# A change to a kernel

A Trainium2 kernel in raw Bass. Each change is traced through the code before it is run; then its result is given, and at the end why.

## The inputs

From the reference program:

~~~python
D_MODEL = 1024
BATCH = 1
SEQ = 512
DEPTH = 1
D_MIX = D_MODEL
D_LRU = D_MIX // 2
LRU_HEADS = 8
LRU_HEAD_DIM = D_LRU // LRU_HEADS
CONV_WIDTH = 4
LRU_C = 8.0
D_FOURIER = D_MIX - D_LRU
FOURIER_GROUPS = 4
FOURIER_GROUP_DIM = D_FOURIER // FOURIER_GROUPS
D_IN_PROJ = 2 * D_LRU + D_FOURIER
N_EXPERTS = 16
CAPACITY_FACTOR = 2
D_FF_EXPERT = 2 * D_MODEL
EPS = 1e-6
CHUNK = 64
LEFT_CHUNKS = 8
BAND_CHUNKS = LEFT_CHUNKS + 1
BAND = BAND_CHUNKS * CHUNK
N_HEADS = 8
HEAD_DIM = 64
ATTN_WIDTH = N_HEADS * HEAD_DIM
MAX_REL = 128
N_REL = CHUNK + MAX_REL
ATTN_SCALE = 1.0 / math.sqrt(HEAD_DIM)
NEG_INF = -1e30
SSM_WIDTH = 512
SSM_GROUP = 16
SSM_GROUPS = SSM_WIDTH // SSM_GROUP
SSM_STATE = 64
DT_MIN = 0.001
DT_MAX = 0.1
NORM_EPS = 1e-6
IN_COLS = 4 * ATTN_WIDTH + 2 * SSM_WIDTH + 2 * D_MODEL
SPLITS = list(np.cumsum([ATTN_WIDTH, ATTN_WIDTH, ATTN_WIDTH, ATTN_WIDTH, SSM_WIDTH, SSM_WIDTH, D_MODEL])[:])
_drawn_inputs = setup_inputs
def setup_inputs(seed=0):
    out = dict(first_inputs(seed))
    for name, value in second_inputs(seed + 1).items():
        if name != "x":
            out[name + "_2"] = value
    return out
def setup_inputs(seed=0):
    import zlib
    import numpy as np
    out = dict(_drawn_inputs(seed))
    spreads = {}
    factors = {'norm1_g': 3.136,
     'conv_b': 2.914,
     'lru_ba_f': 8.0,
     'lru_bx_f': 8.0,
     'lru_ba_b': 8.0,
     'lru_bx_b': 8.0,
     'norm2_g': 3.665,
     'normf_g': 2.712,
     'norm_gain_2': 8.0,
     'rel_bias_2': 8.0,
     'ssm_a_re_2': 64.0,
     'ssm_a_im_2': 64.0,
     'ssm_log_dt_2': 64.0,
     'ssm_b_re_2': 64.0,
     'ssm_b_im_2': 64.0,
     'ssm_c_re_2': 64.0,
     'ssm_c_im_2': 64.0,
     'b_glu_2': 53.947,
     'gate_bias_2': 40.359,
     'final_gain_2': 7.792}
    for name, (base, spread) in spreads.items():
        noise = np.random.default_rng([zlib.crc32(name.encode()), seed]).standard_normal(out[name].shape)
        drawn = base * np.exp(spread * noise) if base else spread * noise
        out[name] = __import__('jax').numpy.asarray(drawn.astype(out[name].dtype))
    for name, factor in factors.items():
        out[name] = (out[name] * factor).astype(out[name].dtype)
    return out
~~~

## The kernel

This version passes the check below. Parts that the changes do not touch are left out, as marked.

~~~python
from contextlib import ExitStack
import numpy as np
import concourse.bass as bass
from concourse import mybir
f32, f32r = mybir.dt.float32, mybir.dt.float32r
ALU = mybir.AluOpType
ACT = mybir.ActivationFunctionType
AX = mybir.AxisListType.X
P = 128
S = 512
D = 1024
TT = S // P
KT = D // P
# ... lines 14 to 17 left out
NE = 16
CAP = 2 * S // NE
# ... lines 20 to 41 left out
UNIT = 2048
RING = 12
# ... lines 44 to 46 left out
E_UNITS = 12
WIDE_RING = RING // 2
EARLY = 3
MOE_RING = WIDE_RING + EARLY
TURN = 3
FIRST = (0, 1, 3, 2, 4, 5)
# ... lines 53 to 56 left out
MOE_END = B1_UNITS + NE * E_UNITS
# ... lines 58 to 66 left out
HALF = S // 2
# ... lines 68 to 70 left out
class Jobs:
    def __init__(self, bank_full, unit_used):
        self.bank_full, self.unit_used = bank_full, unit_used
        self.uses, self.told, self.of, self.turn = [0] * 8, [0] * 8, {}, 0
    def add(self, name, bank=None, unit=None):
# ... lines 76 to 87 left out
    def before(self, name):
        return self.of[name][1]
    def end(self, name):
        return self.of[name][2]
def build(nc, x, cols_d, cst_d, wbd_d, w_in, dft_s, w_out, w_gate, w_up, w_down, gf_d, w_in2, relp,
          bc_d, w_glu, w_ao, w_so, w_out2, gfin_d, out, u_dram, y_dram, x_dram, l_dram):
    with ExitStack() as ctx:
        base = (nc.sbuf_base + 31) // 32 * 32
        ends = {}
# ... lines 97 to 106 left out
        def area_r(name, off, *shape):
            return area(name, off, *shape, dtype=f32r)
        def flat(v):
            return v.rearrange("p a b -> p (a b)")
# ... lines 111 to 113 left out
        xres = area("xres", RING * UNIT, TT, D)
# ... lines 115 to 118 left out
        added, turned_rows = nrm, xres
# ... lines 120 to 123 left out
        stat = area("stat", ends["cst"], 64)
# ... lines 125 to 127 left out
        slot_row = area("slot_row", ends["kneg"], 1, dtype=mybir.dt.uint32)
        Z = ends["slot_row"]
        ident, dft, slotrow = cst[:, 0:P], cst[:, P:3 * P], cst[:, 3 * P:3 * P + CAP]
        group_of = cst[:, 3 * P + CAP:NCST]
        def col(name, i=0, n=1):
            return cols[:, COL[name] + i:COL[name] + i + n]
# ... lines 134 to 148 left out
        aff = area("aff", Z, TT, NE + 2)
        posT = area("posT", ends["aff"], TT, NE + 2)
        sel = area("sel", ends["posT"], TT, CAP)
        gsel = area("gsel", ends["sel"], TT, 2, CAP)
        gselT = area("gselT", ends["gsel"], TT, P)
        xinT = area("xinT", ends["gselT"], KT, CAP)
        xg = area("xg", ends["xinT"], 512)
        th = area("th", ends["xg"], 2, 512)
        act = area("act", ends["th"], 2, 512)
        actT = area("actT", ends["act"], KT, P)
        eo = area("eo", ends["actT"], 512)
        score = area("score", ends["xg"], S, parts=NE)
        top = area("top", ends["score"], 8, parts=NE)
        taken = area("taken", ends["top"], S, parts=NE)
        rank = area("rank", ends["taken"], S, parts=NE)
        ones = area("ones", ends["rank"], S, parts=NE)
        logT = area("logT", ends["xinT"], P)
        assert ends["ones"] <= ends["eo"]
# ... lines 167 to 172 stand in the diff
        qT = area("qT", 0 * UNIT, CT, S)
        kT = area("kT", 1 * UNIT, CT, S)
        v_s = area("v_s", 2 * UNIT, TT, LRU)
        zaT = area("zaT", 3 * UNIT, CT, S)
        zsT = area("zsT", 11 * UNIT, CT, S)
        gaT = area("gaT", 6 * UNIT, KT, S)
        assert ends["gaT"] <= RING * UNIT
        hi_b2 = [ring_r[s] for s in B2_HI]
        att_a = area("att_a", ends["xres"], 10 * P)
# ... lines 182 to 220 left out
        yT = qT
# ... lines 222 to 228 left out
        bank = [ctx.enter_context(nc.psum_tensor(f"bank{b}", [P, 512], f32)) for b in range(8)]
        def sem(name):
            return ctx.enter_context(nc.semaphore(name))
        ring_full = [sem(f"ring_full{s}") for s in range(RING)]
        moe_full = [sem(f"moe_full{s}") for s in range(MOE_RING)]
        extra_full = sem("extra_full")
        unit_used = sem("unit_used")
        w_hi, w_lo = sem("w_hi"), sem("w_lo")
        hi_ready, lo_ready = sem("hi_ready"), sem("lo_ready")
        x_saved, x_back = sem("x_saved"), sem("x_back")
        bank_full = [sem(f"bank_full{b}") for b in range(8)]
        bank_read = [sem(f"bank_read{b}") for b in range(8)]
        x_in = [sem(f"x_in{t}") for t in range(TT)]
        cols_in, cst_in, gf_in, rel_in = sem("cols_in"), sem("cst_in"), sem("gf_in"), sem("rel_in")
        bc_in, gfin_in = sem("bc_in"), sem("gfin_in")
        dve_step, act_step, pool_step = sem("dve_step"), sem("act_step"), sem("pool_step")
        square_sum, root_mean, normed = sem("square_sum"), sem("root_mean"), sem("normed")
        folded = sem("folded")
        pad_zero, halves, lam_ln, k_ready = (
            sem("pad_zero"), sem("halves"), sem("lam_ln"), sem("k_ready"))
        swap_in, decay_ready, gate_squared = sem("swap_in"), sem("decay_ready"), sem("gate_squared")
        conv_ready, acts_ready, m2_ready, root_ready, lru_done = (
            sem("conv_ready"), sem("acts_ready"), sem("m2_ready"), sem("root_ready"), sem("lru_done"))
        gelu_in, gelu_tanh, gt_free = sem("gelu_in"), sem("gelu_tanh"), sem("gt_free")
        soft_in, aff_ready, pos_ready = (
            sem("soft_in"), sem("aff_ready"), sem("pos_ready"))
        nearly, sel_ready, gsel_ready, tanh_ready, act_ready = (
            sem("nearly"), sem("sel_ready"), sem("gsel_ready"), sem("tanh_ready"), sem("act_ready"))
        u_out, u_in, y_out, y_in = sem("u_out"), sem("u_in"), sem("y_out"), sem("y_in")
        l_out, toep_in = sem("l_out"), sem("toep_in")
        prep_in, prep_exp, prep_sin, sin_arg = (
            sem("prep_in"), sem("prep_exp"), sem("prep_sin"), sem("sin_arg"))
        wext_ready, wc_ready, pw_ready, states_ready = (
            sem("wext_ready"), sem("wc_ready"), sem("pw_ready"), sem("states_ready"))
        bbd_ready, ygelu_in, ytanh, y_ready = (
            sem("bbd_ready"), sem("ygelu_in"), sem("ytanh"), sem("y_ready"))
        max_ready, exp_ready, prob_ready = sem("max_ready"), sem("exp_ready"), sem("prob_ready")
        th_ready, glu_ready, merged = sem("th_ready"), sem("glu_ready"), sem("merged")
        between, final_ready, stored = sem("between"), sem("final_ready"), sem("stored")
        x_sums, gained, gained_sums = sem("x_sums"), sem("gained"), sem("gained_sums")
# ... lines 269 to 277 stand in the diff
        order_b1 = [("in", 0), ("in", 1), ("in", 2), ("in", 3), ("lru", 0), ("in", 4), ("in", 5), ("lru", 1), ("in", 6),
                    ("in", 7), ("lru", 2), ("in", 8)] + [("four", c) for c in range(2)] + [("mid", 0)] + [
            ("in", 9), ("in", 10), ("lru", 3)] + [("mix", g) for g in range(CT)] + [("in", 11)]
        W_LRU, W_DFT = 5, 6
        jobs.turn = 0
        in_units = (0, 1, 2, 3, 4, 7)
        for what, n in order_b1:
            if what == "in":
                jobs.add(f"in{n}", unit=in_units[n // 2] if n % 2 else None)
            elif what == "four":
                for half in range(2):
                    jobs.add(f"four{n}_{half}")
            elif what == "lru":
                for i in range(4):
                    jobs.add(f"lru{n}_{i}", unit=W_LRU if (n, i) == (CT - 1, 3) else None)
            elif what == "mid":
# ... lines 294 to 303 left out
        jobs.add("logits", jobs.bank("out1"))
        jobs.add("scoreT", 2)
        jobs.add("posT", 3)
        jobs.uses[0] += 2
        jobs.told[0] += 2
        moe_uses, moe_told = list(jobs.uses), list(jobs.told)
# ... lines 310 to 317 stand in the diff
            jobs.told[b] += LAST * EF[b] + LF[b]
        for k in range(KT):
            jobs.add(f"yT{k}", k)
        Y_ORDER = (0, 4, 1, 5, 2, 6, 3, 7)
        M = MOE_END
        jobs.turn = 0
# ... lines 324 to 331 left out
        SCORE_AT = {t: (b, sum((q + 1) * P for _, q in tiles[:n])) for b, tiles in enumerate(SCORE_TILES)
                    for n, t in enumerate(tiles)}
# ... lines 334 to 369 left out
        def was_read(eng, name):
            eng.wait_ge(bank_read[jobs.bank(name)], jobs.before(name) + 1)
        def read(name, ins):
            ins.then_inc(bank_read[jobs.bank(name)], 1)
        def slot_of(unit):
            return unit % RING if unit < MOE_END else B2_SLOTS[unit - MOE_END]
        moe_ring = [wide[s] for s in FIRST] + early
        def place(n):
            return n if n < MOE_RING else n - 1
# ... lines 379 to 425 left out
        def _(sp):
            def load(unit, src, inner):
                s = slot_of(unit)
                if unit >= MOE_END:
# ... lines 430 to 432 left out
                    sp.wait_ge(unit_used, last + 1)
                    if v == SLOT8_BACK:
                        sp.wait_ge(*jobs.end(f"pv{PAIRS - 1}"))
                elif unit >= RING:
                    sp.wait_ge(unit_used, unit - RING + 1)
                sp.dma_start(view(unit, inner), src).then_inc(ring_full[s], 16)
            for t in range(TT):
                sp.dma_start(xres[:, t, :], x[t * P:(t + 1) * P, :]).then_inc(x_in[t], 16)
            w_in_k = w_in.rearrange("(k p) n -> p k n", p=P)
            for i, c in enumerate((0, 1, 4, 5, 2, 3)):
                load(in_units[i], w_in_k[:, :, 256 * c:256 * c + 256], 256)
                if i == 1:
                    load(W_LRU, wbd_d.rearrange("p (k n) -> p k n", n=P), P)
            sp.dma_start(ring[W_DFT][:, 0:NDFT], dft_s).then_inc(ring_full[W_DFT], 16)
            w_out_m = w_out.rearrange("(m p) n -> p m n", p=P)
            for u, m in enumerate((4, 6, 0, 2)):
                if u >= 2:
# ... lines 450 to 462 stand in the diff
                    s = FIRST[n]
                    sp.wait_ge(unit_used, (6, 9, 9, 7, 9, B1_UNITS - 1)[s] + 1)
                elif n == WIDE_RING:
                    sp.wait_ge(unit_used, B1_UNITS)
                elif n == WIDE_RING + 1:
                    sp.wait_ge(*jobs.end("logitT"))
                elif n == MOE_RING:
                    sp.wait_ge(square_sum, 2 * TT)
                elif n > MOE_RING:
                    sp.wait_ge(unit_used, B1_UNITS + place(n) - MOE_RING + 1)
                if n == MOE_RING:
# ... lines 474 to 486 stand in the diff
                load(MOE_END + u, w2[:, :, 256 * c:256 * c + 256], 256)
                if u == RING2 - 1:
                    for t in range(TT):
                        sp.wait_ge(between, t + 1)
                        sp.dma_start(x_dram[t * P:(t + 1) * P, :], added[:, t, :]).then_inc(x_saved, 16)
            sp.wait_ge(x_saved, 16 * TT)
            sp.wait_ge(slot_x2_out, 16)
            sp.wait_ge(*jobs.end(f"pv{PAIRS - 1}"))
            sp.dma_start(added, x_dram.rearrange("(t p) n -> p t n", p=P)).then_inc(x_back, 16)
            k_ao, k_glu, k_so = (w.rearrange("(k p) n -> p k n", p=P) for w in (w_ao, w_glu, w_so))
            for u, (k_w, c) in enumerate(((k_ao, 0), (k_glu, 512), (k_glu, 0), (k_ao, 512), (k_so, 0), (k_so, 512))):
                load(MOE_END + 20 + u, k_w[:, :, c:c + 512], 512)
            for i in range(4):
                load(MOE_END + 26 + i, w_out2.rearrange("(m p) n -> p m n", p=P)[:, 2 * i:2 * i + 2, :], D)
            for o in range(2 * TT):
                t, h = o // 2, slice(o % 2 * 512, o % 2 * 512 + 512)
                sp.wait_ge(final_ready, o + 1)
                sp.dma_start(out[t * P:(t + 1) * P, h], added[:, t, h]).then_inc(stored, 16)
            sp.wait_ge(stored, 16 * 2 * TT)
        @block.tensor
        def _(pe):
            def start(name, **kw):
                b = jobs.bank(name)
                if jobs.before(name):
                    pe.wait_ge(bank_read[b], jobs.before(name))
                return bank[b]
            def finish(name, ins):
                who, _ = jobs.end(name)
                ins.then_inc(who, 1)
# ... lines 516 to 583 left out
            def out_project(prefix, rows, unit0, ms, rows_ready, router=False):
                for u, m0 in enumerate(ms):
# ... lines 586 to 601 left out
                    if not tail:
                        last.then_inc(unit_used, 1)
            pe.wait_ge(cst_in, 16)
            transposes("xT", 0, nrm)
            for what, n in order_b1:
# ... lines 607 to 614 left out
                elif what == "four":
                    if n == 0:
                        pe.wait_ge(folded, 2)
                    for part in range(2):
                        b = start(f"four{n}_{part}")
                        rows = (fold, mixT[:, CT:2 * CT, 0:HALF])[part]
# ... lines 621 to 672 left out
            finish("logits", pe.transpose(b[:, 0:P], logT, ident))
            pe.wait_ge(aff_ready, 1)
            b = start("scoreT")
            for t in range(TT):
                last = pe.transpose(b[0:NE, t * P:(t + 1) * P], aff[:, t, 0:NE], ident)
            finish("scoreT", last)
            pe.wait_ge(nearly, 1)
            busy(3)
            pe.wait_ge(pos_ready, 1)
            b = start("posT")
            for t in range(TT):
# ... lines 684 to 695 stand in the diff
                for k in ks:
                    b = start(f"yT{k}")
                    for t in range(TT):
                        pe.matmul(b[:, t * P:(t + 1) * P], turned_rows[:, t, k * P:(k + 1) * P], ident,
                                  is_transpose=True, start=(t == 0), stop=False)
            def gathered_transposes():
                for j in range(4):
                    last = pe.transpose(bank[0][:, j * P:(j + 1) * P],
                                        xg[:, 2 * P * (j // 2) + j % 2:2 * P * (j // 2 + 1):2], ident)
                last.then_inc(bank_full[0], 1)
            def expert(e, turn, r, final=False):
                first = turn is None
                def bank_free(b, n):
                    pe.wait_ge(bank_read[b], e * EU[b] + (moe_uses[b] + n))
                def arrived(m):
                    if first and m == MOE_RING:
                        pe.wait_ge(extra_full, 16)
                        return extra
                    n = place(m if first else (r + 1) * E_UNITS + m)
                    loads = 16 * (n // MOE_RING + 1)
                    pe.wait_ge(moe_full[n % MOE_RING], loads if first else turn * (16 * TURN * E_UNITS // MOE_RING) + loads)
                    return moe_ring[n % MOE_RING]
                bank_free(0, 0 if first else -1)
                for b in range(1, 5):
                    bank_free(b, 0)
                for m in range(KT):
                    w = arrived(m).rearrange("p (i n) -> p i n", i=2)
                    for i in range(2):
                        k = 2 * (m // 2) + i
                        for q in range(4):
                            o = 64 * (q % 2)
# ... lines 727 to 744 stand in the diff
                pe.wait_ge(gsel_ready, e + 1)
                bank_free(1, 1)
# ... lines 747 to 784 stand in the diff
                bank_free(1, 2)
                bank_free(7, 1)
                for o, b in enumerate(SCATTER):
                    t, n = o // 2, o % 2
                    bank_free(b, EU[b] - 1)
                    pe.matmul(bank[b][:, :], gselT[64 * n:64 * n + 64, t, :], eo[64 * n:64 * n + 64, :],
                              start=True, stop=True).then_inc(bank_full[b], 1)
            pe.wait_ge(sel_ready, 1)
            pe.wait_ge(bank_read[0], moe_uses[0] - 2)
            gather()
            pe.wait_ge(bank_read[0], moe_uses[0] - 1)
            gathered_transposes()
            expert(0, None, 0)
            TURNS = NE // TURN - 1
            with pe.Fori(0, TURNS) as i:
                for r in range(TURN):
# ... lines 801 to 919 left out
            for u, (what, n0) in enumerate(last_units):
                tile, rows = operands[what]
# ... lines 922 to 926 left out
        def _(act_e):
# ... lines 928 to 934 left out
            def squares(n0, first=None):
                for t in range(TT):
                    if first is not None:
                        first(t)
                    act_e.activation(nrm[:, t, :], xres[:, t, :], ACT.Square,
                                     accum_out=stat[:, n0 + t:n0 + t + 1]).then_inc(square_sum, 1)
# ... lines 941 to 947 left out
            def weights_hi(unit):
                loaded(act_e, unit)
                if unit in (8, 9):
                    act_e.wait_ge(unit_used, unit - 3)
                elif unit == 10:
                    act_e.wait_ge(gt_free, CT)
                elif unit in in_units[2:]:
                    act_e.wait_ge(unit_used, in_units[in_units.index(unit) - 2] + 1)
                elif unit in (M, M + 1):
                    s = B2_HI[unit - M]
                    act_e.wait_ge(unit_used, last_of[s // 2] + 1)
                elif unit > M:
                    act_e.wait_ge(unit_used, unit - 1)
                act_e.activation(hi_of(unit), used(unit, ring[slot_of(unit)]), ACT.Copy).then_inc(w_hi, 1)
            def tile_hi(dst, src, **kw):
                act_e.activation(dst, src, ACT.Copy, **kw).then_inc(hi_ready, 1)
# ... lines 964 to 974 left out
            def gates(c):
                if c == 0:
                    act_e.wait_ge(k_ready, 1)
                for d in range(2):
# ... lines 979 to 993 left out
                    act_e.activation(tile[:, 0, :], tile[:, 2, :], ACT.Square).then_inc(acts_ready, 1)
# ... lines 995 to 1003 left out
            def gelu_tanhs(c):
                act_e.wait_ge(gelu_in, c + 1)
                act_e.activation(lrux[:, c, 0:S], lrux[:, c, 0:S], ACT.Tanh, scale=GELU_C * GELU_A).then_inc(gelu_tanh, 1)
            def gate_out(c):
# ... lines 1008 to 1010 left out
                act_e.activation(lrux[:, c, 0:S], mixT[:, c, :], ACT.Square).then_inc(gate_squared, 1)
# ... lines 1012 to 1058 left out
            for t in range(TT):
                was_read(act_e, f"out{2 * t + 1}")
                act_e.activation(nrm[:, t, :], xres[:, t, :], ACT.Square,
                                 accum_out=stat[:, 8 + t:9 + t]).then_inc(square_sum, 1)
# ... lines 1063 to 1068 left out
            for t in range(TT):
                last = act_e.activation(aff[:, t, 0:NE], bank[jobs.bank("logits")][:, 32 * t:32 * t + NE], ACT.Exp,
                                        scale=stat[:, 12 + t:13 + t], bias=stat[:, 16 + t:17 + t],
                                        accum_out=stat[:, 20 + t:21 + t])
# ... lines 1073 to 1075 left out
            read("posT", act_e.activation(posT[:, :, 0:NE], bank[jobs.bank("posT")][:, 0:TT * NE].rearrange("p (t e) -> p t e", t=TT),
                                          ACT.Copy))
            act_e.wait_ge(bank_full[0], moe_told[0] - 1)
            act_e.activation(xg, bank[0][:, :], ACT.Copy).then_inc(bank_read[0], 1)
            def expert(e, final=False):
                def filled(b, n):
                    act_e.wait_ge(bank_full[b], e * EF[b] + (moe_told[b] + n + 1))
                if final:
                    for t in range(TT):
                        b = SCATTER[2 * t + 1]
                        act_e.wait_ge(bank_read[b], e * EU[b] + moe_uses[b])
                        if t:
                            act_e.wait_ge(x_sums, t)
                        act_e.activation(flat(act), added[:, t, :], ACT.Square, scale=D ** -0.5,
                                         accum_out=stat[:, 24 + t:25 + t]).then_inc(x_sums, 1)
                        act_e.wait_ge(gained, t + 1)
                        if t:
# ... lines 1093 to 1100 stand in the diff
                if not final:
# ... lines 1102 to 1124 stand in the diff
            act_e.activation(prep[:, 0, :], col("log_dt", 0, GP), ACT.Exp).then_inc(prep_exp, 1)
            act_e.wait_ge(prep_in, 2)
            act_e.activation(prep[:, 3, :], prep[:, 1, :], ACT.Exp).then_inc(prep_exp, 1)
            act_e.activation(prep[:, 4, :], prep[:, 1, :], ACT.Exp, scale=float(T8)).then_inc(prep_exp, 1)
            act_e.wait_ge(sin_arg, 1)
            act_e.activation(prep[:, 7, :], prep[:, 5, :], ACT.Sin, scale=0.5).then_inc(prep_sin, 1)
            act_e.activation(prep[:, 6, :], prep[:, 5, :], ACT.Sin).then_inc(prep_sin, 1)
            def staged(c):
                name = f"proj{c}"
                full(act_e, name)
                read(name, act_e.activation(uT[:, c, :, :],
                                            bank[jobs.bank(name)][:, :].rearrange("p (j t) -> p t j", t=T8), ACT.Copy))
# ... lines 1137 to 1152 left out
            for i in range(STEPS):
                weights_hi(M + 9 + i)
                if i % 2 == 0 and i < HEADS:
                    for a in range(2):
                        for q in range(TT):
                            act_e.wait_ge(max_ready, TT * (i + a) + q + 1)
                            act_e.activation(att_tile(a, q), att_tile(a, q), ACT.Exp, bias=top_of(a, q),
                                             accum_out=sum_of(a, q)).then_inc(exp_ready, 1)
                for n in range(2):
                    name, g = f"gate{2 * i + n}", 2 * i + n
                    full(act_e, name)
                    src = bank[jobs.bank(name)][:, :]
                    if g < 2 * CT:
                        dst = (zaT if g < CT else zsT)[:, g % CT, :]
                        if g == CT:
                            act_e.wait_ge(slot_x2_out, 16)
                        act_e.activation(dst, src, ACT.Tanh, scale=0.5).then_inc(th_ready, 1)
                    else:
                        j = g - 2 * CT
                        dst = (gaT if j < KT else gsT)[:, j % KT, :]
# ... lines 1173 to 1193 left out
                if i in (GELU_STEP, GELU_STEP + 1):
                    cs = range(2 * (i - GELU_STEP), 2 * (i - GELU_STEP) + 2)
                    for c in cs:
                        act_e.wait_ge(ygelu_in, c + 1)
                        act_e.activation(tmp[:, c % 2, :], tmp[:, c % 2, :], ACT.Tanh, scale=GELU_C).then_inc(ytanh, 1)
# ... lines 1199 to 1221 left out
            for o in range(2 * TT):
                was_read(act_e, f"fin{o}")
                h = slice(o % 2 * 512, o % 2 * 512 + 512)
                act_e.activation(turned_rows[:, o // 2, h], added[:, o // 2, h], ACT.Square, scale=D ** -0.5,
                                 accum_out=stat[:, 40 + o:41 + o]).then_inc(square_sum, 1)
        @block.gpsimd
        def _(pool):
# ... lines 1229 to 1251 left out
            pool.wait_ge(unit_used, B1_UNITS + WIDE_RING + EARLY)
# ... lines 1253 to 1264 left out
            pool.wait_ge(bank_full[0], moe_told[0] + LAST * EF[0])
            for n in range(2):
                pool.dma_start(gf_half[64 * n:64 * n + 64, :], gf_d[512 * n:512 * n + 512].partition_broadcast(64)
                               ).then_inc(gf_half_in, 16)
            pool.wait_ge(bank_read[6], jobs.before("yT6"))
            pool.tensor_tensor(stat[:, 50:51], stat[:, 49:50], stat[:, 62:63], ALU.pow).then_inc(slot_root, 1)
            pool.tensor_tensor(stat[:, 51:52], stat[:, 48:49], stat[:, 62:63], ALU.pow).then_inc(slot_root, 1)
# ... lines 1272 to 1278 stand in the diff
            for h in range(HEADS):
                pool.dma_start(relb[:, h, :], bass.AP(tensor=relp.tensor, offset=h * (REL + P), ap=[[1, P], [1, REL]])
                               ).then_inc(rel_in, 16)
            for c in range(CT):
                was_read(pool, f"proj{c}")
            pool.dma_start(u_dram.rearrange("(c p) t j -> p c t j", p=P), uT).then_inc(u_out, 16)
# ... lines 1285 to 1288 left out
            def output_table(c):
                if c:
                    was_read(pool, "score0_1")
                    scratch = flat(relb[:, 0:2, :])
# ... lines 1293 to 1332 left out
            pool.dma_start(yT, y_dram.rearrange("(c p) t j -> p c (t j)", p=P)).then_inc(y_in, 16)
# ... lines 1334 to 1343 left out
        def _(dve):
# ... lines 1345 to 1349 left out
            def tt(out_, a, b, op):
                return dve.tensor_tensor(out_, a, b, op)
            def stt(out_, a, s, b, op0, op1):
                return dve.scalar_tensor_tensor(out_, a, s, b, op0, op1)
# ... lines 1354 to 1358 left out
            def weights_lo(unit):
                dve.wait_ge(w_hi, split_units.index(unit) + 1)
                tt(used(unit, ring_r[slot_of(unit)]), used(unit, ring[slot_of(unit)]), hi_of(unit),
                   ALU.subtract).then_inc(w_lo, 1)
            def tile_lo(tile, dst, src, hi):
                high_stands(dve, tile)
                tt(dst, src, hi, ALU.subtract).then_inc(lo_ready, 1)
# ... lines 1366 to 1374 left out
            tt(kneg, kneg, col("lam", 0, 2 * CT), ALU.max).then_inc(halves, 1)
# ... lines 1376 to 1398 left out
            def recurrence_inputs(c):
                for d in range(2):
                    dve.wait_ge(acts_ready, 2 * c + d + 1)
                    stt(gt[:, d, 3, :], gt[:, d, 0, :], 1.0, gt[:, d, 3, :], ALU.add, ALU.mult).then_inc(m2_ready, 1)
# ... lines 1403 to 1414 left out
            def folds():
# ... lines 1416 to 1421 left out
                tt(f[:, :, 1:HALF], f[:, :, 1:HALF], f[:, :, S - 1:HALF:-1], ALU.subtract).then_inc(folded, 1)
# ... lines 1423 to 1430 left out
            def gated_lru(c):
                dve.wait_ge(gelu_tanh, c + 1)
                link(stt(mixT[:, c, :], lrux[:, c, 0:S], 1.0, mixT[:, c, :], ALU.add, ALU.mult))
                stt(mixT[:, c, :], mixT[:, c, :], 0.5, conv[:, c, :], ALU.mult, ALU.mult).then_inc(lru_done, 1)
            def gelu_cubes():
                for c in range(CT):
                    dve.wait_ge(gate_squared, c + 1)
                    g = lrux[:, c, 0:S]
                    stt(g, g, 1.0 / GELU_A, mixT[:, c, :], ALU.add, ALU.mult).then_inc(gelu_in, 1)
# ... lines 1440 to 1505 left out
            dve.tensor_copy(aff[:, :, NE:NE + 1], col("place", 0, TT).unsqueeze(2))
# ... lines 1507 to 1531 left out
            def select(e):
                return tt(sel, posT[:, :, bass.ds(e, 1)].to_broadcast([P, TT, CAP]),
                          slotrow.unsqueeze(1).to_broadcast([P, TT, CAP]), ALU.is_equal)
            def gated(e):
                return tt(gsel, sel.unsqueeze(2).to_broadcast([P, TT, 2, CAP]),
                          aff[:, :, bass.ds(e, 1)].unsqueeze(3).to_broadcast([P, TT, 2, CAP]), ALU.mult)
            def gathered():
                tt(xinT.rearrange("p (q j) c -> p j q c", j=4),
                   bank[0][:, :].rearrange("p (j q c) -> p j q c", j=4, q=2),
                   col("g2w", 0, KT).rearrange("p (q j) -> p j q", j=4).unsqueeze(3).to_broadcast([P, 4, 2, CAP]),
                   ALU.mult).then_inc(bank_read[0], 1)
            select(0).then_inc(sel_ready, 1)
            dve.wait_ge(sel_ready, 1)
            gated(0).then_inc(gsel_ready, 1)
            dve.wait_ge(bank_full[0], moe_told[0])
# ... lines 1547 to 1560 stand in the diff
                slot_products(e)
                filled(1, 0)
                dve.wait_ge(sel_ready, e + 2)
                if plain:
                    dve.tensor_copy(gsel, sel.unsqueeze(2).to_broadcast([P, TT, 2, CAP])).then_inc(gsel_ready, 1)
                else:
                    gated(e + 1).then_inc(gsel_ready, 1)
                filled(0, 0)
                if not plain:
                    dve.wait_ge(gsel_ready, e + 2)
                    select(e + 2).then_inc(sel_ready, 1)
                filled(0, 1)
                gathered()
                for o, b in enumerate(SCATTER):
# ... lines 1575 to 1577 left out
                    if first:
                        stt(r, xres[:, o // 2, cs], stat[:, o // 2:o // 2 + 1], bank[b][:, :], ALU.mult,
                            ALU.add).then_inc(bank_read[b], 1)
                    else:
                        tt(r, r, bank[b][:, :], ALU.add).then_inc(bank_read[b], 1)
            expert(0, False, True)
            with dve.Fori(1, LAST - 1) as e:
                expert(e)
            expert(LAST - 1, True)
            def last_full(b, n):
                dve.wait_ge(bank_full[b], LAST * EF[b] + (moe_told[b] + n + 1))
            dve.tensor_scalar(stat[:, 40:44], posT[:, :, LAST:NE].rearrange("p a b -> p (a b)"), 0.0, None, ALU.is_equal)
            dve.wait_ge(gf_in, 16)
            for t in range(TT):
                for b in SCATTER[2 * t:2 * t + 2]:
                    dve.wait_ge(bank_read[b], LAST * EU[b] + moe_uses[b])
                tt(turned_rows[:, t, :], added[:, t, :], gfb, ALU.mult).then_inc(gained, 1)
            for t in range(TT):
# ... lines 1596 to 1602 stand in the diff
            dve.wait_ge(gsel_ready, NE)
# ... lines 1604 to 1626 stand in the diff
            dve.tensor_scalar(slot_x2, th[:, 0, :], stat[:, 51:52], None, ALU.mult).then_inc(slot_x2_ready, 1)
            weights_lo(M + 1)
            def p(n):
                return prep[:, n, :]
            def cmul(dst, a, b, s):
                tt(s[0], a[0], b[0], ALU.mult)
# ... lines 1633 to 1635 left out
                tt(dst[0], s[0], s[1], ALU.subtract)
                link(tt(dst[1], s[2], s[3], ALU.add))
            dve.wait_ge(between, TT)
            dve.memset(flat(prep), 0.0).then_inc(prep_in, 1)
            dve.wait_ge(prep_exp, 1)
            tt(p(1), col("a_re", 0, GP), p(0), ALU.mult)
# ... lines 1642 to 1730 left out
            def states(c):
# ... lines 1732 to 1742 left out
                tt(t3, vr, rs, ALU.mult).then_inc(bank_read[jobs.bank(name)], 1)
# ... lines 1744 to 1778 left out
            def gelu_end(c):
                dve.wait_ge(ytanh, c + 1)
                stt(yT[:, c, :], tmp[:, c % 2, :], 1.0, yT[:, c, :], ALU.add, ALU.mult).then_inc(y_ready, 1)
                dve.wait_ge(y_ready, c + 1)
            def scores_out(p, a):
                h = 2 * p + a
                for q in range(TT):
                    b, at = SCORE_AT[a, q]
                    name, nk, dst = f"score{p}_{b}", (q + 1) * P, att_tile(a, q)
                    full(dve, name)
                    src = bank[jobs.bank(name)][:, at:at + nk]
# ... lines 1790 to 1800 left out
                    dve.tensor_reduce(top_of(a, q), dst, AX, ALU.max, negate=True).then_inc(max_ready, 1)
# ... lines 1802 to 1807 left out
            for i in range(STEPS):
# ... lines 1809 to 1825 left out
                for n in range(2):
                    g = 2 * i + n
                    if g < 2 * CT:
                        name = f"gate{g}"
                        dst = (zaT if g < CT else zsT)[:, g % CT, :]
# ... lines 1831 to 1910 left out
def lay_out(i):
# ... lines 1912 to 1922 left out
    parts = {
# ... lines 1924 to 1977 left out
~~~

## The check

Each version is built for the chip and then run in the instruction-level simulator with its race detector on. The run must end, and the outputs must be finite and agree with the reference within bounds. A version can fail by a data race, a semaphore race, a deadlock, NaN or inf, wrong values, a read of memory that it has not written, or a refusal by the build. The simulator fills memory that was never written with NaN and refuses most reads of bytes that still belong to an earlier tile.

## Change 1, to the kernel above

~~~diff
--- before.py
+++ after.py
@@ -167,6 +167,8 @@
         gf_half = area("gf_half", ends["actT"], 512)
         paired = area("paired", ends["posT"], P)
         slot_x2 = area("slot_x2", 11 * UNIT, 512)
+        chosenT = area_r("chosenT", ends["gsel"], S)
+        slot_hi, slot_lo = (area_r(n, ends["th"] + i * 512, 512) for i, n in enumerate(("slot_hi", "slot_lo")))
         early = [area(f"early{EARLY - 1}", ends["nrm"], WIDE)]
         early += [area(f"early{i}", ends["eo"] + i * WIDE, WIDE) for i in range(EARLY - 1)]
         xT = [area("xT_a", ends["mixT"], KT // 2, S), area("xT_b", ends["gt"], KT // 2, S)]
@@ -269,9 +271,9 @@
         x_root = sem("x_root")
         gf_half_in, pairs_ready, slot_sums, slot_gained = (
             sem("gf_half_in"), sem("pairs_ready"), sem("slot_sums"), sem("slot_gained"))
-        slot_root, slot_normed, slot_x2_ready, slot_x2_out = (
-            sem("slot_root"), sem("slot_normed"), sem("slot_x2_ready"), sem("slot_x2_out"))
-        row_known = sem("row_known")
+        slot_root, slot_high, slot_low, slot_x2_ready, slot_x2_out = (
+            sem("slot_root"), sem("slot_high"), sem("slot_low"), sem("slot_x2_ready"), sem("slot_x2_out"))
+        down_rows = [sem(f"down_rows{i}") for i in range(2)]
         jobs = Jobs(bank_full, unit_used)
         for k in range(KT):
             jobs.add(f"xT{k}", k)
@@ -310,8 +312,8 @@
         EU = [3, 3, 2, 1, 1, 2, 2, 2]
         EF = [3, 2, 1, 1, 1, 2, 2, 1]
         SCATTER = (1, 2, 3, 4, 5, 6, 7, 0)
-        LU = [1, 2, 2, 0, 0, 1, 2, 1]
-        LF = [1, 1, 1, 0, 0, 1, 2, 0]
+        LU = [0, 2, 1, 0, 0, 1, 3, 0]
+        LF = [0, 1, 0, 0, 0, 1, 3, 1]
         LAST = NE - 1
         for b in range(8):
             jobs.uses[b] += LAST * EU[b] + LU[b]
@@ -450,13 +452,17 @@
                     sp.wait_ge(unit_used, in_units[2 + u] + 1)
                 load(8 + u, w_out_m[:, m:m + 2, :], D)
             sp.wait_ge(unit_used, 8)
-            def load_expert(e, m, dst, arrived):
+            def load_expert(e, m, dst, arrived, parts=False):
                 if m < KT:
                     w, j = (w_gate, w_up)[m % 2], m // 2
                     src = w[bass.ds(e, 1), 2 * j * P:(2 * j + 2) * P, :].rearrange("a (p i) n -> p (a i n)", i=2)
                 else:
                     j = m - KT
                     src = w_down[bass.ds(e, 1), 4 * j * P:(4 * j + 4) * P, :].rearrange("a (p i) n -> p (a i n)", i=4)
+                    if parts:
+                        sp.dma_start(dst[:, 0:2 * D], src[:, 0:2 * D]).then_inc(down_rows[0], 16)
+                        sp.dma_start(dst[:, 2 * D:3 * D], src[:, 2 * D:3 * D]).then_inc(down_rows[1], 16)
+                        dst, src = dst[:, 3 * D:], src[:, 3 * D:]
                 sp.dma_start(dst, src).then_inc(arrived, 16)
             for n in range(E_UNITS):
                 if n < WIDE_RING:
@@ -474,13 +480,16 @@
                     load_expert(0, n, extra, extra_full)
                 else:
                     load_expert(0, n, moe_ring[place(n) % MOE_RING], moe_full[place(n) % MOE_RING])
-            with sp.Fori(0, NE // TURN) as i:
+            def load_turn(i, final=False):
                 for r in range(TURN):
                     for m in range(E_UNITS):
                         n = (r + 1) * E_UNITS + m
                         sp.wait_ge(unit_used, i * (TURN * E_UNITS) + (B1_UNITS + n - MOE_RING + 1))
                         load_expert(i * TURN + (r + 1), m, moe_ring[place(n) % MOE_RING],
-                                    moe_full[place(n) % MOE_RING])
+                                    moe_full[place(n) % MOE_RING], final and (r, m) == (TURN - 1, E_UNITS - 1))
+            with sp.Fori(0, NE // TURN - 1) as i:
+                load_turn(i)
+            load_turn(NE // TURN - 1, True)
             w2 = w_in2.rearrange("(k p) n -> p k n", p=P)
             order = [8, 9, 0, 1, 2, 3, 4, 5, 6, 7, 10, 11] + list(range(12, 20))
             for u, c in enumerate(order):
@@ -684,12 +693,12 @@
                 last = pe.transpose(b[:, t * NE:(t + 1) * NE], rank[:, t * P:(t + 1) * P], ident[0:NE, 0:NE])
             finish("posT", last)
             pe.wait_ge(normed, 2 * TT)
-            def gather(rows=xres):
+            def gather(rows=xres, b=0):
                 for t in range(TT):
                     for q in range(2):
-                        last = pe.matmul(bank[0][CAP * q:CAP * q + CAP, :], sel[:, t, :],
-                                         rows[:, t, 512 * q:512 * q + 512], start=(t == 0), stop=(t == TT - 1))
-                last.then_inc(bank_full[0], 1)
+                        last = pe.matmul(bank[b][CAP * q:CAP * q + CAP, :], sel[:, t, :],
+                                         rows[:, t, 512 * q:512 * q + 512], start=(t == 0), stop=(t == TT - 1 and b == 0))
+                last.then_inc(bank_full[b], 1)
             def other_rows(*ks):
                 for t in range(TT):
                     pe.wait_ge(normed, 2 * TT + t + 1)
@@ -727,18 +736,26 @@
                             last = pe.matmul(bank[1 + 2 * (m % 2) + q // 2][o:o + 64, :], xinT[:, k, :],
                                              w[:, i, q * 512:(q + 1) * 512], start=(k == 0), stop=(k == KT - 1))
                     last.then_inc(unit_used, 1)
+                    if final and m == 2:
+                        pe.wait_ge(gsel_ready, e + 1)
+                        bank_free(6, 0)
+                        for t in range(TT):
+                            last = pe.matmul(bank[6][:, 0:2], gsel[:, t, :, :].rearrange("p a b -> p (a b)"), aff[:, t, LAST:NE + 1],
+                                             start=(t == 0), stop=(t == TT - 1))
+                        last.then_inc(bank_full[6], 1)
                     if final and m == 3:
-                        for b in range(8):
-                            if b not in range(1, 5):
-                                bank_free(b, 0)
-                        gather(added)
+                        for b in (5, 6, 7, 0):
+                            bank_free(b, 0)
+                        gather(added, 7)
+                    if final and m == 6:
+                        other_rows(0)
                 if not final:
                     pe.wait_ge(sel_ready, e + 2)
                     bank_free(0, 0)
                     gather()
                 for b in range(2):
                     pe.wait_ge(act_ready, 2 * e + (b + 1))
-                    bank_free(5 + b, 0)
+                    bank_free(5 + b, b if final else 0)
                     for q in range(4):
                         last = pe.transpose(bank[5 + b][:, q * P:(q + 1) * P], act[:, b, q:4 * P:4], ident)
                     last.then_inc(bank_full[5 + b], 1)
@@ -747,38 +764,48 @@
                 for t in range(TT):
                     last = pe.transpose(bank[1][:, t * P:(t + 1) * P], gsel[:, t, :, :].rearrange("p a b -> p (a b)"), ident)
                 last.then_inc(bank_full[1], 1)
-                if final:
-                    bank_free(2, 1)
-                    for t in range(TT):
-                        last = pe.matmul(bank[2][:, 0:2], gsel[:, t, :, :].rearrange("p a b -> p (a b)"), aff[:, t, LAST:NE + 1],
-                                         start=(t == 0), stop=(t == TT - 1))
-                    last.then_inc(bank_full[2], 1)
                 bank_free(5, 1)
-                bank_free(6, 1)
+                bank_free(6, 2 if final else 1)
                 bank_free(7, 0)
                 for j in range(4):
-                    w = arrived(KT + j).rearrange("p (i n) -> p i n", i=4)
+                    parts = final and j == 3
+                    if not parts:
+                        w = arrived(KT + j).rearrange("p (i n) -> p i n", i=4)
                     for i in range(4):
                         at = 64 * (j % 2)
+                        if parts and i == 0:
+                            pe.wait_ge(down_rows[0], 16)
+                            w = moe_ring[place((r + 1) * E_UNITS + KT + j) % MOE_RING].rearrange("p (i n) -> p i n", i=4)
+                        elif parts and i == 2:
+                            pe.wait_ge(down_rows[1], 16)
+                        elif parts and i == 3:
+                            arrived(KT + j)
                         for n in range(2):
                             last = pe.matmul(bank[7][64 * n:64 * n + 64, :], actT[:, j // 2 * 4 + i, at:at + 64],
-                                             w[:, i, n * 512:n * 512 + 512], start=(j == 0 and i == 0),
+                                             w[:, i, n * 512:n * 512 + 512], start=(j == 0 and i == 0 and not final),
                                              stop=(j == 3 and i == 3))
                     last.then_inc(unit_used, 1)
-                    if final and j < 3:
-                        other_rows(*((3, 4), (0, 5), (1, 2))[j])
+                    if final and j == 0:
+                        other_rows(5)
                 if final:
+                    other_rows(1, 2)
+                    pe.wait_ge(slot_sums, 1)
+                    pe.wait_ge(slot_gained, 1)
                     other_rows(7)
                     pe.wait_ge(pairs_ready, 1)
                     pe.wait_ge(slot_sums, 2)
-                    bank_free(6, 1)
+                    bank_free(6, 2)
                     pe.matmul(bank[6][:, 0:2], paired, stat[:, 44:46], start=True, stop=True).then_inc(bank_full[6], 1)
+                    other_rows(3, 4)
                     other_rows(6)
-                    pe.wait_ge(slot_normed, 1)
-                    for k in Y_ORDER:
-                        n, c = 64 * (k // 4), (k % 4) * P
-                        finish(f"yT{k}", pe.matmul(bank[k][:, :], act[n:n + 64, 0, c:c + P], flat(gselT)[n:n + 64, :],
-                                                   start=False, stop=True))
+                    for slots, ready, done in ((slot_hi, slot_high, False), (slot_lo, slot_low, True)):
+                        pe.wait_ge(ready, 1)
+                        for k in Y_ORDER:
+                            n, c = 64 * (k // 4), (k % 4) * P
+                            last = pe.matmul(bank[k][:, :], slots[n:n + 64, c:c + P], chosenT[n:n + 64, :],
+                                             start=False, stop=done)
+                            if done:
+                                finish(f"yT{k}", last)
                     return
                 bank_free(0, 1)
                 gathered_transposes()
@@ -1093,8 +1120,6 @@
                             act_e.wait_ge(gained_sums, t)
                         act_e.activation(flat(actT), turned_rows[:, t, :], ACT.Square, scale=D ** -0.5,
                                          accum_out=stat[:, 32 + t:33 + t]).then_inc(gained_sums, 1)
-                    filled(0, 0)
-                    act_e.activation(xg, bank[0][:, :], ACT.Copy).then_inc(bank_read[0], 1)
                 act_e.wait_ge(unit_used, e * E_UNITS + (B1_UNITS + KT - 1))
                 for b in range(2):
                     act_e.activation(th[:, b, :], bank[1 + b][:, :], ACT.Tanh, scale=0.5).then_inc(tanh_ready, 1)
@@ -1102,23 +1127,26 @@
                     filled(0, 0)
                     act_e.activation(xg, bank[0][:, :], ACT.Copy).then_inc(bank_read[0], 1)
                 for b in range(2):
-                    filled(5 + b, 0)
+                    filled(5 + b, b if final else 0)
                     act_e.activation(actT[:, 4 * b:4 * b + 4, :].rearrange("p a b -> p (a b)"), bank[5 + b][:, :],
                                      ACT.Copy).then_inc(bank_read[5 + b], 1)
                 filled(1, 0)
-                act_e.activation(flat(gselT), bank[1][:, :], ACT.Copy).then_inc(bank_read[1], 1)
+                act_e.activation(chosenT if final else flat(gselT), bank[1][:, :], ACT.Copy).then_inc(bank_read[1], 1)
                 if not final:
                     act_e.wait_ge(unit_used, e * E_UNITS + (B1_UNITS + E_UNITS))
                     act_e.activation(eo, bank[7][:, :], ACT.Copy).then_inc(bank_read[7], 1)
             with act_e.Fori(0, LAST) as e:
                 expert(e)
             expert(LAST, True)
-            act_e.wait_ge(bank_read[7], jobs.before("yT7"))
-            act_e.activation(flat(xinT), xg, ACT.Square, scale=D ** -0.5, accum_out=stat[:, 44:45]).then_inc(slot_sums, 1)
+            act_e.wait_ge(unit_used, MOE_END)
+            act_e.activation(flat(xinT), bank[7][:, :], ACT.Square, scale=D ** -0.5,
+                             accum_out=stat[:, 44:45]).then_inc(slot_sums, 1)
             act_e.wait_ge(slot_gained, 1)
             act_e.activation(th[:, 1, :], th[:, 0, :], ACT.Square, scale=D ** -0.5,
                              accum_out=stat[:, 45:46]).then_inc(slot_sums, 1)
             weights_hi(M)
+            act_e.wait_ge(slot_root, 1)
+            act_e.activation(slot_hi, th[:, 0, :], ACT.Copy, scale=stat[:, 50:51]).then_inc(slot_high, 1)
             scaled_hi("yT", "gb2", Y_ORDER)
             weights_hi(M + 1)
             act_e.wait_ge(prep_in, 1)
@@ -1272,7 +1300,7 @@
             full(pool, "yT7")
             pool.dma_start(bc.rearrange("p a g c -> p (a g c)"), bc_d).then_inc(bc_in, 16)
             pool.wait_ge(x_saved, 16 * TT)
-            pool.wait_ge(row_known, 1)
+            pool.wait_ge(bank_read[6], LAST * EU[6] + moe_uses[6] + 1)
             pool.wait_ge(slot_x2_ready, 1)
             pool.indirect_dma_start(x_dram.rearrange("t (a c) -> (t a) c", a=2),
                                     bass.IndirectOffsetOnAxis(ap=slot_row, axis=0), slot_x2, None).then_inc(slot_x2_out, 16)
@@ -1547,14 +1575,14 @@
             gathered()
             dve.wait_ge(gsel_ready, 1)
             select(1).then_inc(sel_ready, 1)
-            def slot_products(e):
+            def slot_products(e, factor=0.5):
                 for b in range(2):
                     dve.wait_ge(tanh_ready, 2 * e + (b + 1))
                     stt(th[:, b, :], th[:, b, :], 1.0, bank[1 + b][:, :], ALU.add, ALU.mult).then_inc(bank_read[1 + b], 1)
                 dve.wait_ge(unit_used, e * E_UNITS + (B1_UNITS + KT))
                 for b in range(2):
                     dve.wait_ge(bank_read[1 + b], e * EU[1 + b] + (moe_uses[1 + b] + 1))
-                    stt(act[:, b, :], th[:, b, :], 0.5, bank[3 + b][:, :], ALU.mult, ALU.mult).then_inc(act_ready, 1)
+                    stt(act[:, b, :], th[:, b, :], factor, bank[3 + b][:, :], ALU.mult, ALU.mult).then_inc(act_ready, 1)
             def expert(e, plain=False, first=False):
                 def filled(b, n):
                     dve.wait_ge(bank_full[b], e * EF[b] + (moe_told[b] + n + 1))
@@ -1596,7 +1624,7 @@
                 dve.wait_ge(root_mean, 2 * TT + t + 1)
                 r = turned_rows[:, t, :]
                 dve.tensor_scalar(r, r, stat[:, 36 + t:37 + t], stat[:, 40 + t:41 + t], ALU.mult, ALU.mult).then_inc(normed, 1)
-            last_full(0, 0)
+            last_full(7, 0)
             for t in range(TT):
                 dve.wait_ge(x_root, t + 1)
                 stt(added[:, t, :], added[:, t, :], stat[:, 28 + t:29 + t], gfb, ALU.mult, ALU.mult).then_inc(between, 1)
@@ -1604,23 +1632,20 @@
             for n in range(2):
                 last = tt(paired[:, 64 * n:64 * n + 64], ident[:, 0:64], ident[:, 64:128], ALU.add)
             last.then_inc(pairs_ready, 1)
-            slot_products(LAST)
-            last_full(2, 0)
-            dve.tensor_copy(stat[:, 46:48], bank[2][:, 0:2]).then_inc(bank_read[2], 1)
-            dve.wait_ge(bank_read[2], jobs.before("yT2"))
-            tt(slot_row, stat[:, 47:48], col("half"), ALU.add).then_inc(row_known, 1)
-            dve.wait_ge(bank_read[0], jobs.before("yT0"))
+            last_full(6, 0)
+            dve.tensor_scalar(stat[:, 46:47], bank[6][:, 0:1], 0.5, None, ALU.mult)
+            tt(slot_row, bank[6][:, 1:2], col("half"), ALU.add).then_inc(bank_read[6], 1)
+            dve.wait_ge(bank_read[6], LAST * EU[6] + moe_uses[6] + 1)
+            slot_products(LAST, stat[:, 46:47])
+            dve.wait_ge(gf_half_in, 32)
             dve.wait_ge(unit_used, MOE_END)
-            stt(xg, bank[7][:, :], stat[:, 46:47], xg, ALU.mult, ALU.add).then_inc(bank_read[7], 1)
-            dve.wait_ge(gf_half_in, 32)
-            dve.wait_ge(bank_read[7], jobs.before("yT7"))
-            tt(th[:, 0, :], xg, gf_half, ALU.mult).then_inc(slot_gained, 1)
-            last_full(6, 1)
+            tt(th[:, 0, :], bank[7][:, :], gf_half, ALU.mult).then_inc(slot_gained, 1)
+            last_full(6, 2)
             link(dve.tensor_scalar(stat[:, 48:49], bank[6][:, 0:1], EPS, None, ALU.add))
             stt(stat[:, 49:50], stat[:, 48:49], EPS, bank[6][:, 1:2], ALU.mult, ALU.add).then_inc(bank_read[6], 1)
-            dve.wait_ge(slot_root, 1)
+            dve.wait_ge(slot_high, 1)
             dve.wait_ge(slot_gained, 1)
-            dve.tensor_scalar(act[:, 0, :], th[:, 0, :], stat[:, 50:51], None, ALU.mult).then_inc(slot_normed, 1)
+            stt(slot_lo, th[:, 0, :], stat[:, 50:51], slot_hi, ALU.mult, ALU.subtract).then_inc(slot_low, 1)
             weights_lo(M)
             scaled_lo("yT", "gb2", Y_ORDER, hT_lo2)
             dve.wait_ge(slot_root, 2)
~~~

### Trace

1. Hunks in order.
- Areas: `chosenT` (f32r, at `ends["gsel"]`, 512) aliases `gselT`; `slot_hi` and `slot_lo` (f32r) alias `act[:,0,:]` and `act[:,1,:]`.
- Semaphores: `slot_normed` and `row_known` go; `slot_high`, `slot_low` and two `down_rows` come.
- `LU`/`LF` change for banks 0, 1, 2, 6, 7.
- SP: the last down unit arrives as three DMAs; the last turn is peeled.
- PE: `gather` takes a bank; the final gather goes to bank 7; slot data go to bank 6 at m==2; the down product accumulates onto the gather; the row order changes; the yT products become hi/lo.
- ACT: bank 7 square, `chosenT`, `slot_hi`.
- Pool: waits on `bank_read[6]`.
- DVE: `factor`, early bank 6 read, `slot_lo`.

2. Do the read counts match `LU = [0,2,1,0,0,1,3,0]`? Bank 1: `slot_products` and the `chosenT` copy, 2. Bank 2: `slot_products`, 1. Banks 3 and 4 have no increment; PE has waited for both `act_ready` values before `other_rows(3, 4)`. Bank 5: the actT copy, 1. Bank 6: the `slot_row` op, the actT copy and the `stat[:,49:50]` op, 3. Banks 0 and 7: 0. The later yT waits are met exactly.

3. Fills against `LF = [0,1,0,0,0,1,3,1]`: bank 1 gsel transposes 1; bank 5 act transposes 1; bank 6 slot data, transposes and sums 3; bank 7 gather 1. Waiters: `last_full(6,0)`, ACT `filled(6,1)`, `last_full(6,2)` and `last_full(7,0)` ask for 1, 2, 3 and 1. These agree. Pool's gf_half wait asks for `moe_told[0]+45`, which expert 14's last scatter supplies.

4. Bank 6 hand-over: transposes with b=1 call `bank_free(6,1)`, so they follow the DVE `slot_row` read. The sums matmul calls `bank_free(6,2)`, after the actT copy. `other_rows(6)` waits for all three. Each increment is ordered after the former, so Pool's "+1" wait can be met first only by the `slot_row` op.

5. Is `added` complete when gathered at m==3? Banks 1 to 4 are waited at expert entry, 5, 6, 7, 0 just before the gather. DVE overwrites `added` only after `last_full(7, 0)`, and writes `paired` over `sel` after that too. `gsel_ready` 16 comes from expert 14 (e+2), so the m==2 read has its data.

6. Does the accumulation in bank 7 survive? The gather sets start at t==0 for q=0 (partitions 0-63) and q=1 (64-127), in different quadrants. The Trainium skill's PSUM page says `first_mm` clears only the bank on the quadrants written, so neither start harms the other. All 512 columns have their bits set, and the down products use `start=False` with the same layout, 64n rows for column half n. Nothing else writes bank 7 until `other_rows(7)`. The sum is residual plus down product.

7. Is the gate right? Row 64n+c of bank 6 holds `aff` of expert 15 and the place of slot c. `stat[:,46:47]` is half the gate. `act` rows are slots too (o=64*(q%2)), so the factor scales each slot and passes through the down product linearly. The DVE write of column 46 precedes the `slot_row` op, and a wait on that op's increment stands before `slot_products`; the queue is strict FIFO, so the pointer scalar is not read behind an unfinished neighbour. One PSUM input per DVE instruction holds in every new op.

8. SP: the peeled turn has i=4, r=0..2, experts 13, 14, 15. The last unit has n=47, `place` 46, slot 1, and PE computes the same `(r + 1) * E_UNITS + KT + j` if its final call has r=2; that call is left out, as before. Pieces are 2048, 1024 and 1024 columns of 4096; PE waits `down_rows[0]` for i=0 and 1, `down_rows[1]` for i=2, and `moe_full` for i=3. The last piece still adds 16 to `moe_full`, and the two new semaphores have one DMA each, so no partial counts mix.

9. Deadlock question: DVE now waits for banks 7 and 6 before `slot_products`. PE issues those at m==3 and m==2 with no need of the last `slot_products`. `other_rows(0)` at m==6 needs `normed`, which DVE adds before `last_full(7, 0)`. ACT's squares precede its tanh and need only `gained`. At the tail: PE j==3 gives `MOE_END`; ACT gives slot_sums 1, DVE slot_gained, ACT slot_sums 2, PE the sums matmul, DVE bank 6, Pool slot_root, ACT `slot_hi`, DVE `slot_lo`, PE. `weights_hi(M)` sits in that chain; the printed waits need used units and a load, not yT. No cycle.

10. Aliases: `slot_hi` overwrites `act[:,0,:]` after `MOE_END`, when the act transposes are done. `slot_lo` follows `slot_high`. `chosenT` is written after `filled(1, 0)`, behind expert 14's scatters on PE's ordered queue. The Square output into `xinT` waits for `MOE_END`. `slot_lo` keeps `act[:,1,:]` live longer; the next user of those bytes, the `bc` load, stands behind yT on Pool. Other B2 overlays are left out.

11. Values: `chosenT` is 0/1, exact in f32r; hi plus lo carries `th*stat50`. Both passes use `start=False` onto row transposes, and the last finishes yT. `stat[:,50:51]` reaches DVE through slot_root, ACT, slot_high.

12. Bank 7 at the end: ACT does `activation(flat(xinT), bank[7][:, :], ACT.Square` and DVE does `tt(th[:, 0, :], bank[7][:, :], gf_half`. Both wait only for `unit_used, MOE_END`, so they may run together. The Trainium skill's PSUM page counts two engines reading one bank × quadrant as a collision on the chip. The accesses are both reads, so no value depends on their order under ordinary memory semantics. Whether the simulator's detector reports two reads is not settled by any printed line. PE's overwrite is ordered: it waits `slot_sums` 1 and `slot_gained` 1 before `other_rows(7)`.

13. Weighing: counts, accumulation, layout and the wait chain close. The riskiest access is the unordered pair of bank 7 reads; against a write it is closed by the two PE waits, while read against read remains a chip hazard that a race detector may ignore. The forecast is a pass, with that bank conflict as the main way to fail.

Verdict before the run: it passes the check (chance of passing: 68 in 100).

### Result

The version failed with a data race.

~~~text
PsumBankConflict: PSUM bank conflict (core 0): Activation READ(bank7) and the earlier DVE READ(bank7) both use PSUM bank 7, partitions 0-31, and nothing orders them: the earlier instruction is DVE instruction #411 and engine Activation is only synchronized with DVE instructions through #410.
Prior Instruction I-6613 : DVE TensorTensor wait:S[unit_used]>=204 out=[dt.float32@th_119_set:[[1024, 128], [1, 512]]] in=[dt.float32@bank7_set:[[512, 128], [1, 512]], dt.float32@gf_half_129_set:[[512, 128], [1, 512]]] op=AluOpType.mult  update:S[slot_gained]++1
Current Instruction I-5336 : ACT Activation wait:S[unit_used]>=204 out=[dt.float32@xinT_117_set:[[512, 128], [1, 512]], dt.float32@stat_88_set+44:[[64, 128], [1, 1]]] in=[dt.float32@bank7_set:[[512, 128], [1, 512]], 0, 0.03125, 0] func=ActivationFunctionType.Square  update:S[slot_sums]++1
~~~

## Trying a fix

Step 12 found it. I-5336, the Activation `Square` of `bank[7]`, and I-6613, DVE #411, the multiply by `gf_half`, wait only for `unit_used` 204, so ACT knows DVE through #410. ACT's existing `slot_gained` wait supplies the missing order once it stands before both squares.

~~~diff
--- before.py
+++ after.py
@@ -1140,7 +1140,7 @@
             expert(LAST, True)
             act_e.wait_ge(unit_used, MOE_END)
+            act_e.wait_ge(slot_gained, 1)
             act_e.activation(flat(xinT), bank[7][:, :], ACT.Square, scale=D ** -0.5,
                              accum_out=stat[:, 44:45]).then_inc(slot_sums, 1)
-            act_e.wait_ge(slot_gained, 1)
             act_e.activation(th[:, 1, :], th[:, 0, :], ACT.Square, scale=D ** -0.5,
                              accum_out=stat[:, 45:46]).then_inc(slot_sums, 1)
~~~

The DVE multiply increments `slot_gained` when it ends, so ACT's read of bank 7 now follows it. The multiply needs `gf_half_in` and `MOE_END`, neither of which needs the moved square, so no cycle forms. No count or area changes, and PE still waits for both reads before `other_rows(7)`. The remaining risk is a second fault behind this one, in the hi/lo tail or in the left-out users of the reused areas. Chance of passing: 80 in 100.

The patched version passed the check.

The pass confirms that ordering the two reads of bank 7 is enough for the check; the patched version was not run on a chip. The patch cures the fault and gives up only their overlap. PE's own `slot_gained` wait is now implied by its `slot_sums` wait. The try's "wait only for `unit_used` 204" is false for DVE, which also stands behind `dve.wait_ge(gf_half_in, 32)`.

## Why change 1 failed

The deciding rule comes from the message and the Trainium skill's PSUM page: two engines must not access one PSUM bank and quadrant unordered, and a read against a read counts.

Before change 1, DVE alone read the last expert's down product from bank 7. ACT waited for `bank_read[7]` and squared `xg` in SBUF.

A chip could be harmed. The PSUM page measured ScalarE-read against VectorE-read on one bank and quadrant raising `PSUM_COLLISION`, mostly with wrong data.

The trace in hindsight. Step 12 found the exact pair, then set it aside because "no value depends on their order under ordinary memory semantics", and step 13 called it something "a race detector may ignore".

That assumption was never checked. The PSUM page, which step 12 cited, includes reads against reads and reports wrong data from colliding readers. With no wait between the two instructions, the forecast should have been a failure. The two PE waits that step 13 leaned on order PE's later write to bank 7, not ACT against DVE. Step 12's "Both wait only for `unit_used, MOE_END`" also passes over DVE's `gf_half_in` wait, which orders nothing between the two reads.

Step 7 also argued loosely. A strict FIFO queue does not make a same-engine pointer scalar visible, by the Trainium skill's VectorE page. The line that closes that point is the wait on `bank_read[6]` after the later `slot_row` op, which step 7 also names. Step 1 counted bank 1 among the banks whose `LU`/`LF` change. Its entries stay 2 and 1, and only those of banks 0, 2, 6 and 7 change. Step 9 said that ACT's squares "need only `gained`"; the printed code also makes them wait for `bank_read[b]`, `x_sums` and `gained_sums`, Neither slip had a part in this failure.

To carry over. When a change lets ScalarE and VectorE both read the same quadrant of a PSUM bank, look for a wait that orders the two reads themselves. A shared wait on the producer does not order them, and two reads of one bank and quadrant already conflict.
